# A change to a kernel

A Trainium2 kernel in raw Bass. Each change is traced through the code before it is run; then its result is given, and at the end why.

## The inputs

From the reference program:

~~~python
D_MODEL = 1024
BATCH = 1
SEQ = 256
DEPTH = 2
DEC_BATCH = 8
DEC_SEQ = 1
PAST_LEN = 2048
PAGE_SIZE = 128
POOL_WIDTH = D_MODEL // 2
POOL_WINDOWS = (2, 4, 8, 16)
POOL_GROUPS = len(POOL_WINDOWS)
POOL_GROUP_DIM = POOL_WIDTH // POOL_GROUPS
POOL_BUF = max(POOL_WINDOWS) - 1
RET_HEADS = 8
RET_HEAD_DIM = 64
RET_WIDTH = RET_HEADS * RET_HEAD_DIM
RET_CHUNK = 128
ROPE_THETA = 10000.0
MIX_WIDTH = POOL_WIDTH + RET_WIDTH
IN_WIDTH = POOL_WIDTH + 4 * RET_WIDTH
D_FF = 2816
N_EXPERTS = 8
TOP_K = 2
D_FF_EXPERT = 1408
N_DENSE = (DEPTH + 1) // 2
N_MOE = DEPTH // 2
PLE_DIM = 256
NORM_EPS = 1e-6
kernel_name = "hymba_pool_retention_moe_step"
_drawn_inputs = setup_inputs
def setup_inputs(seed: int = 0) -> dict:
    key = jax.random.key(seed)
    ks = jax.random.split(key, 24)
    f32 = jnp.float32
    nrm = lambda k, s, sc: jax.random.normal(k, s, f32) * sc
    return {
        "x_prompt": nrm(ks[0], (BATCH, SEQ, D_MODEL), 1.0),
        "x_sample": nrm(ks[1], (DEC_BATCH, DEC_SEQ, D_MODEL), 1.0),
        "state_pool": nrm(ks[2], (DEPTH, DEC_BATCH, POOL_BUF, POOL_WIDTH), 1.0),
        "state_ret": nrm(ks[3], (DEPTH, DEC_BATCH, RET_HEADS, RET_HEAD_DIM, RET_HEAD_DIM), 0.5),
        "p_prompt": nrm(ks[4], (DEPTH, BATCH, SEQ, PLE_DIM), 1.0),
        "p_sample": nrm(ks[5], (DEPTH, DEC_BATCH, DEC_SEQ, PLE_DIM), 1.0),
        "norm1": 1.0 + nrm(ks[6], (DEPTH, D_MODEL), 0.05),
        "w_in": nrm(ks[7], (DEPTH, D_MODEL, IN_WIDTH), D_MODEL ** -0.5),
        "w_pool": nrm(ks[8], (DEPTH, POOL_GROUPS, POOL_GROUP_DIM, POOL_GROUP_DIM), POOL_GROUP_DIM ** -0.5),
        "pool_scale": 1.0 + nrm(ks[9], (DEPTH, POOL_WIDTH), 0.1),
        "w_o": nrm(ks[10], (DEPTH, MIX_WIDTH, D_MODEL), MIX_WIDTH ** -0.5),
        "norm2": 1.0 + nrm(ks[11], (DEPTH, D_MODEL), 0.05),
        "ffn_w_gate": nrm(ks[12], (N_DENSE, D_MODEL, D_FF), D_MODEL ** -0.5),
        "ffn_w_up": nrm(ks[13], (N_DENSE, D_MODEL, D_FF), D_MODEL ** -0.5),
        "ffn_w_down": nrm(ks[14], (N_DENSE, D_FF, D_MODEL), D_FF ** -0.5),
        "moe_router": nrm(ks[15], (N_MOE, D_MODEL, N_EXPERTS), D_MODEL ** -0.5),
        "moe_w_gate": nrm(ks[16], (N_MOE, N_EXPERTS, D_MODEL, D_FF_EXPERT), D_MODEL ** -0.5),
        "moe_w_up": nrm(ks[17], (N_MOE, N_EXPERTS, D_MODEL, D_FF_EXPERT), D_MODEL ** -0.5),
        "moe_w_down": nrm(ks[18], (N_MOE, N_EXPERTS, D_FF_EXPERT, D_MODEL), D_FF_EXPERT ** -0.5),
        "w_ple": nrm(ks[19], (DEPTH, PLE_DIM, D_MODEL), PLE_DIM ** -0.5),
        "w_ple_gate": nrm(ks[20], (DEPTH, D_MODEL, D_MODEL), D_MODEL ** -0.5),
        "final_norm": 1.0 + nrm(ks[21], (D_MODEL,), 0.05),
    }
def setup_inputs(seed=0):
    import zlib
    import numpy as np
    out = dict(_drawn_inputs(seed))
    spreads = {}
    factors = {}
    for name, (base, spread) in spreads.items():
        noise = np.random.default_rng([zlib.crc32(name.encode()), seed]).standard_normal(out[name].shape)
        drawn = base * np.exp(spread * noise) if base else spread * noise
        out[name] = __import__('jax').numpy.asarray(drawn.astype(out[name].dtype))
    for name, factor in factors.items():
        out[name] = (out[name] * factor).astype(out[name].dtype)
    return out
~~~

## The kernel

This version passes the check below. Parts that the changes do not touch are left out, as marked.

~~~python
from contextlib import ExitStack
import numpy as np
import concourse.bass as bass
from concourse import mybir
F32 = mybir.dt.float32
F32R = mybir.dt.float32r
I32 = mybir.dt.int32
ALU = mybir.AluOpType
ACT = mybir.ActivationFunctionType
AX_X = mybir.AxisListType.X
P = 128
D = 1024
DC = D // P
NP = 256
NS = 8
T = NP + NS
DEPTH = 2
POOL_W = 512
PC = POOL_W // P
WINDOWS = (2, 4, 8, 16)
BUF = 15
HEADS, HD = 8, 64
RC = 512 // P
FF = 2816
NE = 8
FE = 1408
# ... lines 27 to 32 left out
PAD = 16
UNIT = 2048
AHEAD = 2
LOW_COLS, HIGH_COLS = 17408, 7168
LANDINGS = 16
# ... lines 38 to 44 stand in the diff
    CONST[_name] = (_at, _n)
    _at += _n
NCONST = _at
FIRST_CONST = P + 1
def constants():
    f = np.float32
    c = np.zeros((P, NCONST), f)
    def put(name, v):
        a, n = CONST[name]
# ... lines 54 to 66 stand in the diff
    put("hvar", np.where(heads == np.arange(HEADS)[None, None, :], f(1.0 / HD), f(0)))
    put("upper", np.where(p[:, None] < p[None, :], f(1), f(0)))
    half = HD // 2
    inv = f(10000.0) ** (-np.arange(half, dtype=f) / f(half))
# ... lines 71 to 77 stand in the diff
    dec = np.zeros((P, 2, RC, CH), f)
    for h in range(HEADS):
        dec[:, h % 2, h // 2] = np.where(rel >= 0, np.exp(log_g[h] * np.maximum(rel, 0)), 0)
    put("decay", dec)
    own = 2 * np.arange(RC)[None, :] + (p[:, None] // HD)
    put("xi", np.exp(log_g[own][:, :, None] * (i + 1)[None, None, :]).astype(f))
    put("zeta", np.exp(log_g[None, :] * (CH - 1 - i)[:, None]).astype(f))
# ... lines 85 to 94 left out
    put("wsel", wsel)
    put("iota", np.broadcast_to(np.arange(CAP, dtype=f), (P, CAP)))
    valid = np.ones((P, 3), f)
    valid[NS:, 2] = 0
    put("valid", valid)
    tokid = p[:, None] + P * np.arange(3)[None, :] + 1
    put("tokid", np.where(valid > 0, tokid, 0).astype(f))
# ... lines 102 to 113 stand in the diff
    h = np.arange(HEADS)[:, None, None]
    return (h == 2 * np.arange(RC)[None, :, None] + np.arange(P)[None, None, :] // HD).astype(np.float32)
Z_ORDER = ((512, "q"), (1024, "k"), (1536, "v"), (0, "u"), (2048, "g"))
W_IN = [("w_in", 0, DC, at + 256 * j, 256) for at, _ in Z_ORDER for j in range(2)]
# ... lines 118 to 125 left out
        for kind in ("gate", "up"):
# ... lines 127 to 149 left out
U_MIX, A_MIX, F_MIX = [0], [0], [0]
# ... lines 151 to 185 left out
def ring(sizes, room, fresh=-1):
    at, taken, out = 0, [], []
    for k, n in enumerate(sizes):
        if at + n > room or k == fresh:
            at = 0
        last = max((i for i, (a, b) in enumerate(taken) if a < at + n and at < b), default=-1)
# ... lines 192 to 198 left out
for _i, (_u, _n) in enumerate(LOADS):
# ... lines 200 to 235 left out
PARTS_AT = {0: 0, 1: 8, 2: 16, 3: 24, 5: 32}
SQUARES_AT = {1: 0, 3: 8, 4: 16, 6: 24}
# ... lines 238 to 249 stand in the diff
_at = 0
for _l in range(DEPTH):
    for _group in AFTER + [LAST[_l]]:
        for _s in _group:
            SIDE[_l, _s] = _at
            _at += 1
SIDE[DEPTH, "norm1"] = _at
# ... lines 257 to 275 left out
def program(nc, t):
    with ExitStack() as ctx:
        at = [16512]
        def place(name, shape, dt=F32, offset=None):
            n = 4 * int(np.prod(shape[1:]))
            if offset is None:
                offset = at[0]
                at[0] += (n + 31) // 32 * 32
            return nc.alloc_sbuf_tensor_at(name, list(shape), dt, offset=offset)
        def sem(name):
            return ctx.enter_context(nc.semaphore(name))
        const = place("const", [P, NCONST])
        low_at = at[0]
# ... lines 289 to 292 left out
        x_at, ple_at = at[0], at[0] + 8 * DC * T
        xh = place("xh", [P, DC, T], F32R)
# ... lines 295 to 301 stand in the diff
        sq = place("sq", [P, 2, T])
# ... lines 303 to 305 left out
        arena = at[0]
        qk = place("qk", [P, 2, RC, T])
        first = place("first", [P, DC, T], F32, arena)
        wsum_at = at[0]
        wsum = place("wsum", [P, PC, PAD + T])
        v = place("v", [P, RC, T], F32, wsum_at)
        sg = place("sg", [P, RC, T])
        upad = place("upad", [P, PC, PAD + T])
        sbd = place("sbd", [P, RC, P])
# ... lines 315 to 324 stand in the diff
        wpool = place("wpool", [P, PC, P])
        pin = place("pin", [P, 2, T])
        mix_at = at[0]
        mh = place("mh", [P, DC, T], F32R)
        ml = place("ml", [P, DC, T], F32R)
        assert at[0] <= 229344, at[0]
# ... lines 331 to 396 left out
        first_in, const_in, layer_in = sem("first_in"), sem("const_in"), sem("layer_in")
        first_hi, first_lo, first_sq, first_sums = sem("first_hi"), sem("first_lo"), sem("first_sq"), sem("first_sums")
        still = sem("still")
        pool_kept, state_out, y_out = sem("pool_kept"), sem("state_out"), sem("y_out")
        acc_full, acc_free = sem("acc_full"), sem("acc_free")
        side_full, side_free = sem("side_full"), sem("side_free")
        part_hi, part_lo, sq_ready, ss_added = sem("part_hi"), sem("part_lo"), sem("sq_ready"), sem("ss_added")
        std_ready = sem("std_ready")
        zeroed, cosed, roped, silu_g = sem("zeroed"), sem("cosed"), sem("roped"), sem("silu_g")
        s_decayed, s_ready, qm_ready = sem("s_decayed"), sem("s_ready"), sem("qm_ready")
        qxi_ready, wsummed, d_ready = sem("qxi_ready"), sem("wsummed"), sem("d_ready")
        osq_ready, og_ready, stdv_ready = sem("osq_ready"), sem("og_ready"), sem("stdv_ready")
        mix_hi, mix_lo = sem("mix_hi"), sem("mix_lo")
        silu_f, scaled_f, f_hi, f_lo = sem("silu_f"), sem("scaled_f"), sem("f_hi"), sem("f_lo")
        ple_hi, ple_lo, gate_ready, ge_ready = sem("ple_hi"), sem("ple_lo"), sem("gate_ready"), sem("ge_ready")
        upper_ready, moe_zeroed, hg_ready = sem("upper_ready"), sem("moe_zeroed"), sem("hg_ready")
        dm_ready, sig_ready, routed, rowstd = sem("dm_ready"), sem("sig_ready"), sem("routed"), sem("rowstd")
        xt_hi, y_ready, trow_in = sem("xt_hi"), sem("y_ready"), sem("trow_in")
        pick_ready, rgv_ready, rg_full, rg_ready = sem("pick_ready"), sem("rgv_ready"), sem("rg_full"), sem("rg_ready")
        ga_full, xe_hi, xe_lo = sem("ga_full"), sem("xe_hi"), sem("xe_lo")
        sgate_ready, hid_ready = sem("sgate_ready"), sem("hid_ready")
        tr_full, hh_ready, hl_ready = sem("tr_full"), sem("hh_ready"), sem("hl_ready")
        y_hi, y_lo, pickt_ready, sc_full, h_added = sem("y_hi"), sem("y_lo"), sem("pickt_ready"), sem("sc_full"), sem("h_added")
        over_ready = sem("over_ready")
        o_landed = [sem("o_landed0"), sem("o_landed1")]
        o_mean, o_std, o_norm = sem("o_mean"), sem("o_std"), sem("o_norm")
        o_used, o_silu, o_done, o_scaled = sem("o_used"), sem("o_silu"), sem("o_done"), sem("o_scaled")
# ... lines 424 to 434 stand in the diff
        def side_bank(l, name):
            return 7 if name == "over" else 4 + SIDE[l, name] % 4
# ... lines 437 to 439 left out
        def h_final(eng, stage, m):
# ... lines 441 to 443 left out
            else:
# ... lines 445 to 449 left out
                eng.wait_ge(acc_free, first + m + 1)
# ... lines 451 to 454 left out
        def unit_half(x, u, half, at=LOW_AT):
            n = COLS[u] // 2
            return x[:, at[u] + half * n:at[u] + (half + 1) * n]
        def unit_hi(u):
# ... lines 459 to 464 stand in the diff
            def __init__(self, half):
# ... lines 466 to 471 left out
        def _(sp):
# ... lines 473 to 490 left out
            def feed_forward():
                for half in range(2):
                    n = Count(half)
                    own = slice(half * FE, (half + 1) * FE)
# ... lines 495 to 544 left out
        def _(pe):
# ... lines 546 to 566 left out
            def first_pair(u):
                H = unit_hi(u).rearrange("p (k w) -> p k w", k=DC)
                L = unit_lo(u).rearrange("p (k w) -> p k w", k=DC)
                for half in range(2):
                    pe.wait_ge(lo_ready if half else first_lo, u + 1)
                    for k in range(4 * half, 4 * half + 4):
                        if u == 0:
                            pe.wait_ge(part_lo, k + 1)
                        for m in range(2):
                            own = slice(m * P, (m + 1) * P)
# ... lines 577 to 582 left out
            def four_chunks(u, n, before, norm):
                for first_row, rows in ((0, 6), (6, 2)):
                    for c in range(4):
# ... lines 586 to 590 left out
                        own = slice(c % 2 * P, (c % 2 + 1) * P)
# ... lines 592 to 621 left out
            def logits(chunks):
                i = SIDE[1, "lg"]
                pe.wait_ge(side_free, i - 3)
# ... lines 625 to 628 left out
            def side_step(l, name):
                i = SIDE[l, name]
                if i >= 4:
                    pe.wait_ge(side_free, i - 3)
                b = bank[side_bank(l, name)]
                if name in ("norm1", "norm2"):
                    pe.wait_ge(first_in, 16)
                    if l + i == 0:
                        for c in range(4):
                            pe.wait_ge(first_sums, c + 1)
                            mm = pe.matmul(b[:, 0:T], mean, first[:, 2 * c, :], start=(c == 0), stop=(c == 3))
                    elif l == DEPTH:
                        pe.wait_ge(ss_added, SQUARES_AT[6] + DC - 2)
                        pe.matmul(b[:, 0:T], mean, ssum[:, :], start=True, stop=False)
                        for m in (DC - 2, DC - 1):
                            pe.wait_ge(sq_ready, SQUARES_AT[6] + m + 1)
                            mm = pe.matmul(b[:, 0:T], mean, sq[:, m % 2, :], start=False, stop=(m == DC - 1))
# ... lines 646 to 676 stand in the diff
                elif name in ("S1", "S2"):
                    blk = int(name == "S2")
                    pe.wait_ge(side_free, SIDE[l, "vt1"] + 1)
# ... lines 680 to 682 left out
                elif name in ("o0", "o1"):
                    blk = int(name[1])
                    pe.wait_ge(side_free, max(SIDE[l, f"sc{blk}1"], SIDE[l, f"vt{blk}"]) + 1)
                    pe.wait_ge(zeroed, 5 * (l + 1))
                    if blk:
                        pe.wait_ge(side_free, SIDE[l, "S1"] + 1)
                        pe.wait_ge(qxi_ready, l + 1)
                    for c in range(RC):
                        out = b[:, c * CH:(c + 1) * CH]
                        vc = vpad[:, blk, c, :, :].rearrange("p a e -> p (a e)")
                        pe.matmul(out, vc[:, 0:P], sc[:, 0, c, :], start=True, stop=False)
# ... lines 694 to 707 stand in the diff
                            a = 2 * (s * RC + c)
                            mm = pe.matmul(b[0:HD, a:a + 2], S[:, s, c, :], qm[:, s, c, :], start=True, stop=True)
                elif name == "tail":
                    pe.wait_ge(acc_free, A_MIX[l] + 16)
                    for g in range(PC):
                        mm = pe.transpose(b[0:BUF + NS, g * P:(g + 1) * P], upad[:, g, PAD + NP - BUF:PAD + T], ident)
# ... lines 714 to 717 left out
                elif name[:2] == "mu":
                    pe.wait_ge(side_free, SIDE[l, "qS"] + 1)
# ... lines 720 to 725 left out
                elif name[:2] == "rb":
                    pe.wait_ge(side_free, SIDE[l, "va"] + 1)
# ... lines 728 to 798 left out
            def scatter(e, m):
# ... lines 800 to 806 left out
                own = slice(m * P, (m + 1) * P)
# ... lines 808 to 834 left out
            def down(e, i):
# ... lines 836 to 850 left out
                for half in range(2):
                    b = bank[y_bank(e) + half][0:CAP, :]
                    own = slice(half * 512, (half + 1) * 512)
# ... lines 854 to 935 left out
            for l in range(DEPTH):
# ... lines 937 to 948 left out
                for first_row in (0, PC):
# ... lines 950 to 952 left out
                    for m in range(4):
# ... lines 954 to 956 left out
                        own = slice(m % 2 * P, (m % 2 + 1) * P)
# ... lines 958 to 994 left out
        def _(act):
# ... lines 996 to 1063 left out
            def hid_hi(e, s, b):
                n = STEPS[s][1] // P
                at = hid_slot(e, 4 * s)
# ... lines 1067 to 1130 left out
            for l in range(DEPTH):
                for j in range(10):
# ... lines 1133 to 1135 left out
                    if j >= 8:
                        for c in range(2 * (j - 8), 2 * (j - 8) + 2):
                            act.wait_ge(acc_free, A_MIX[l] + 16 + c + 1)
                            act.activation(sg[:, c, :], sg[:, c, :], ACT.Silu).then_inc(silu_g, 1)
                for g in range(PC):
                    i = SIDE[l, f"wp{g}"]
                    act.wait_ge(side_full, i + 1)
                    act.activation(mh[:, g, :], bank[4 + i % 4][:, 0:T], ACT.Copy,
                                   scale=pscale[:, l, g:g + 1]).then_inc(mix_hi, 1)
                for c in range(RC):
                    act.wait_ge(side_free, SIDE[l, f"mu{c}"] + 1)
                    act.activation(osq[:, c, :], oc[:, c, :], ACT.Square).then_inc(osq_ready, 1)
                i = SIDE[l, "va"]
                act.wait_ge(side_full, i + 1)
                act.activation(rvar[:, :], bank[4 + i % 4][0:HEADS, 0:T], ACT.Sqrt, bias=C("eps", HEADS)).then_inc(stdv_ready, 1)
# ... lines 1151 to 1157 stand in the diff
                    if j < 3:
                        ahead(U_WO[l] + j)
# ... lines 1160 to 1162 left out
                    if l and j == 2:
                        act.wait_ge(state_out, 128)
                        act.activation(upperr[:, :], C("upper"), ACT.Copy).then_inc(upper_ready, 1)
                        for i in (0, 2, 4):
                            token_hi(i)
                if l == 0:
                    act.wait_ge(state_out, 64)
                if l:
                    for i in (1, 3, 5):
                        token_hi(i)
                    act.wait_ge(side_full, SIDE[1, "rt"] + 1)
                    act.wait_ge(moe_zeroed, 5)
                    b = bank[side_bank(1, "rt")]
                    act.activation(rs[:, 0:2], b[:, 0:2], ACT.Sqrt, bias=C("eps")).then_inc(rowstd, 1)
                    act.activation(rs[0:NS, 2:3], b[0:NS, 2:3], ACT.Sqrt, bias=C("eps", NS)).then_inc(rowstd, 1)
                    experts()
                    act.wait_ge(side_free, SIDE_MOE)
# ... lines 1180 to 1208 left out
        def _(dve):
            steps = 0
            def step(ins):
                nonlocal steps
                steps += 1
                ins.then_inc(dve_step, 1)
                dve.wait_ge(dve_step, steps)
# ... lines 1216 to 1230 left out
            def feed_forward():
                for half in range(2):
                    n = Count(half)
                    for i, (kind, c, w, a, full) in enumerate(PART):
# ... lines 1235 to 1237 left out
                        for m in range(w):
# ... lines 1239 to 1243 left out
                            if kind == "gate":
                                dve.tensor_tensor(tg[:, m, :], b, rstd[:, :], ALU.mult).then_inc(acc_free, 1)
                            elif kind == "up":
                                dve.wait_ge(scaled_f, n.hidden + (c + m + 1))
                                dve.tensor_tensor(hv[:, m, :], b, tg[:, m, :], ALU.mult).then_inc(acc_free, 1)
                            else:
                                dve.tensor_tensor(h[:, c, :], h[:, c, :], b, ALU.add).then_inc(acc_free, 1)
# ... lines 1251 to 1255 left out
            def side(l, name):
                dve.wait_ge(side_full, SIDE[l, name] + 1)
                return bank[side_bank(l, name)]
            def side_step(l, name):
                if name in ("norm1", "norm2"):
                    dve.wait_ge(std_ready, NORM_ORDER[l, name] + 1)
                    dve.reciprocal(rstd[:, :], rstd[:, :]).then_inc(side_free, 1)
# ... lines 1263 to 1276 stand in the diff
                                             C("zeta").unsqueeze(2).to_broadcast([P, HEADS, HD]), ALU.mult)
                elif name[:2] == "vt":
                    last = dve.tensor_copy(vpad[:, int(name[2]), :, 0:3:2, :],
                                           b[:, :].rearrange("p (c a e) -> p c a e", c=RC, a=2))
                elif name == "vs":
# ... lines 1282 to 1284 left out
                    last = dve.tensor_copy(vs2[32:32 + NS, :, :], src[:, :, 1, :])
                elif name[:2] == "sc":
                    hp = int(name[3])
                    last = dve.tensor_tensor(sc[:, hp, :, :], b[:, :].rearrange("p (c n) -> p c n", c=RC),
                                             decay[:, hp, :, :], ALU.mult)
                elif name == "win":
                    last = dve.tensor_tensor(wsum[:, :, PAD + NP:], b[:, 0:PC * NS].rearrange("p (g s) -> p g s", g=PC),
                                             upad[:, :, PAD + NP:], ALU.add)
                elif name == "S1":
                    dve.wait_ge(zeroed, 5 * (l + 1))
                    for hp in range(2):
                        rows = slice(hp * HD, (hp + 1) * HD)
                        last = dve.tensor_copy(sbd[rows, :, rows], b[rows, :].rearrange("p (c n) -> p c n", c=RC)[:, :, rows])
                elif name == "S2":
                    dve.wait_ge(side_free, SIDE[l, "S1"] + 1)
                    for hp in range(2):
                        rows = slice(hp * HD, (hp + 1) * HD)
                        decay_c = C("gchunk")[rows, :].unsqueeze(2).to_broadcast([HD, RC, HD])
                        step(dve.tensor_tensor(s2[rows, :, :], sbd[rows, :, rows], decay_c, ALU.mult))
                        last = dve.tensor_tensor(s2[rows, :, :], s2[rows, :, :],
                                                 b[rows, :].rearrange("p (c n) -> p c n", c=RC)[:, :, rows], ALU.add)
# ... lines 1306 to 1325 stand in the diff
                    dve.wait_ge(mix_hi, 8 * l + g + 1)
                    last = dve.scalar_tensor_tensor(out=ml[:, g, :], in0=b[:, 0:T], scalar=pscale[:, l, g:g + 1],
                                                    in1=mh[:, g, :].bitcast(F32), op0=ALU.mult, op1=ALU.subtract)
                elif name[:2] == "mu":
                    c = int(name[2])
                    if c == 0:
                        dve.wait_ge(side_free, SIDE[l, "qS"] + 1)
                    last = dve.tensor_tensor(oc[:, c, :], o[:, c, :], b[:, 0:T], ALU.subtract)
                elif name == "va":
                    dve.wait_ge(stdv_ready, l + 1)
                    last = dve.reciprocal(rvar[:, :], rvar[:, :])
                elif name[:2] == "rb":
                    c = int(name[2])
                    dve.wait_ge(og_ready, RC * l + c + 1)
                    dve.tensor_tensor(og[:, c, :], og[:, c, :], b[:, 0:T], ALU.mult).then_inc(side_free, 1)
                    if c:
# ... lines 1342 to 1347 stand in the diff
                                  ALU.subtract).then_inc(mix_lo, 1)
            def z_chunk(l, c):
                n = A_MIX[l] + c
                chunk_full(dve, n)
                part, i = divmod(c, 4)
                dst = (qk[:, 0, i, :], qk[:, 1, i, :], v[:, i, :], upad[:, i, PAD:PAD + T], sg[:, i, :])[part]
                if part == 1:
                    dve.scalar_tensor_tensor(out=dst, in0=bank[n % 4][:, 0:T], scalar=float(HD) ** -0.5, in1=rstd[:, :],
                                             op0=ALU.mult, op1=ALU.mult).then_inc(acc_free, 1)
                else:
                    dve.tensor_tensor(dst, bank[n % 4][:, 0:T], rstd[:, :], ALU.mult).then_inc(acc_free, 1)
            def pool_diff(l, g):
                dve.wait_ge(wsummed, PC * l + g + 1)
                dve.wait_ge(side_free, SIDE[l, "win"] + 1)
                early = C("early").rearrange("p (g n) -> p g n", g=PC)[:, g, :]
                step(dve.tensor_tensor(wsum[:, g, PAD:2 * PAD], wsum[:, g, PAD:2 * PAD], early, ALU.mult))
                dve.scalar_tensor_tensor(out=wsum[:, g, PAD:], in0=wsum[:, g, PAD:], scalar=1.0 / WINDOWS[g],
                                         in1=upad[:, g, PAD:], op0=ALU.mult, op1=ALU.subtract).then_inc(d_ready, 1)
# ... lines 1366 to 1381 left out
            def bc(x):
# ... lines 1383 to 1390 left out
            def route():
# ... lines 1392 to 1395 left out
                for j, w in BLK:
                    last = dve.tensor_copy(r["lg"][0:w, j, :], b[0:w, j * NE:(j + 1) * NE])
# ... lines 1398 to 1471 left out
            def hid_lo(e, s, b):
                n = STEPS[s][1] // P
                at = hid_slot(e, 4 * s)
# ... lines 1475 to 1486 left out
            def y_out_lo(e):
                if e < BY_DMA:
                    return
                for half in range(2):
                    own = slice(half * 512, (half + 1) * 512)
# ... lines 1492 to 1545 left out
            def over_expert(e):
# ... lines 1547 to 1552 left out
                for m in range(DC):
                    dve.wait_ge(o_used, e * OVER_PE + (EC + m + 2))
                    dve.tensor_tensor(osg[:, :], bank[0][:, 0:T], orow[:, :], ALU.mult).then_inc(o_scaled, 1)
                    dve.wait_ge(o_scaled, e * DC + (m + 1))
                    dve.tensor_tensor(h[:, m, :], h[:, m, :], osg[:, :], ALU.add).then_inc(o_done, 1)
# ... lines 1558 to 1568 left out
            for l in range(DEPTH):
                for j in range(10):
                    ahead(U_MIX[l] + j)
                    if j == 0:
                        side_step(l, "norm1")
                    for c in (2 * j, 2 * j + 1):
                        z_chunk(l, c)
# ... lines 1576 to 1587 stand in the diff
                    side_step(l, name)
# ... lines 1589 to 1591 left out
                for j in range(4):
                    if j < 3:
                        ahead(U_WO[l] + j)
                    for m in (2 * j, 2 * j + 1):
                        add_h(A_WO[l] + m, m)
                        if l:
                            dve.wait_ge(acc_free, A_WO[1] + m + 1)
                            dve.tensor_scalar(hg[:, m, :], h[:, m, :], gains[:, 3, m:m + 1], None, ALU.mult).then_inc(hg_ready, 1)
                    if l and j == 2:
                        dve.wait_ge(state_out, 128)
# ... lines 1602 to 1647 left out
        def _(pool):
            steps = 0
            def step(ins):
                nonlocal steps
                steps += 1
                ins.then_inc(pool_step, 1)
                pool.wait_ge(pool_step, steps)
# ... lines 1655 to 1686 left out
            def experts():
                pool.wait_ge(ga_full, STEPS_IN)
                for j, w in BLK:
                    pool.wait_ge(unit_used, U_FF[1] + 4 * (j + 2))
                    pool.tensor_tensor(xt[:, j, :], xth[:, j, :].bitcast(F32), xtl[:, j, :].bitcast(F32), ALU.add).then_inc(xt_free, 1)
# ... lines 1692 to 1702 left out
            for m in range(5):
                pool.wait_ge(x_in[m // 2], 16)
                pool.tensor_tensor(first[:, m, :], h[:, m, :], h[:, m, :], ALU.mult).then_inc(pool_step, 1)
                steps += 1
            pool.wait_ge(pool_step, steps)
            for m in range(0, DC, 2):
                if m >= 4:
                    pool.wait_ge(first_sq, m // 2 * 2 - 3)
                pool.tensor_tensor(first[:, m, :], first[:, m, :], first[:, m + 1, :], ALU.add).then_inc(first_sums, 1)
# ... lines 1712 to 1721 stand in the diff
                pool.memset(sbd[:, :, :], 0.0).then_inc(zeroed, 1)
                pool.memset(vpad[:, :, :, 1, :], 0.0).then_inc(zeroed, 1)
# ... lines 1724 to 1750 stand in the diff
                    src, width = upad[:, g, :], 1
                    to_tmp = g % 2 == 1
                    while width < WINDOWS[g]:
                        dst = wtmp if to_tmp else wsum[:, g, :]
                        a = 2 * width - 1
                        ins = pool.tensor_tensor(dst[:, a:PAD + NP], src[:, a:PAD + NP], src[:, a - width:PAD + NP - width],
                                                 ALU.add)
                        width *= 2
                        if width == WINDOWS[g]:
                            ins.then_inc(wsummed, 1)
                            pool.wait_ge(wsummed, PC * l + g + 1)
# ... lines 1762 to 1770 stand in the diff
                pool.dma_start(t["new_pool_sample"][l][:, BUF - 1, :], utail[BUF:BUF + NS, :]).then_inc(state_out, 16)
                for c in range(RC):
                    pool.wait_ge(side_free, SIDE[l, f"mu{c}"] + 1)
                    pool.wait_ge(silu_g, RC * (l + 1))
                    pool.tensor_tensor(og[:, c, :], oc[:, c, :], sg[:, c, :], ALU.mult).then_inc(og_ready, 1)
                if l:
                    pool.wait_ge(state_out, 128)
# ... lines 1778 to 1784 left out
                    pool.dma_start(summed[0:T, :], t["zeros"]).then_inc(sum_clear, 16)
                square_sum(4 if l else 1)
                if l == 0:
                    pool.wait_ge(side_free, SIDE[0, "norm2"] + 1)
# ... lines 1789 to 1794 left out
            pool.wait_ge(state_out, 128)
# ... lines 1796 to 1798 left out
def kernel(**inputs):
# ... lines 1800 to 1807 left out
    arrays = {
        "x": columns(a["x_prompt"], a["x_sample"], D),
        "p": np.ascontiguousarray(np.stack([columns(a["p_prompt"][l], a["p_sample"][l], PLE) for l in range(DEPTH)], 1)),
# ... lines 1811 to 1817 stand in the diff
    }
    for name in ("state_pool", "state_ret", "w_in", "w_pool", "w_o", "ffn_w_gate", "ffn_w_up", "ffn_w_down",
# ... lines 1820 to 1822 left out
    t = {k: nc.dram_tensor(f"in_{k}", list(x.shape), F32, kind="ExternalInput").ap() for k, x in arrays.items()}
# ... lines 1824 to 1829 left out
~~~

## The check

Each version is built for the chip and then run in the instruction-level simulator with its race detector on. The run must end, and the outputs must be finite and agree with the reference within bounds. A version can fail by a data race, a semaphore race, a deadlock, NaN or inf, wrong values, a read of memory that it has not written, or a refusal by the build. The simulator fills memory that was never written with NaN and refuses most reads of bytes that still belong to an earlier tile.

## Change 1, to the kernel above

~~~diff
--- before.py
+++ after.py
@@ -38,7 +38,7 @@
 LOOK = 5632
 CONST = {}
 _at = 0
-for _name, _n in (("mean", P), ("eps", 1), ("ident", P), ("rot", P), ("hmean", P), ("upper", P), ("gap", 7),
+for _name, _n in (("mean", P), ("eps", 1), ("ident", P), ("hmean", P), ("upper", P), ("gap", 7),
                   ("cos", T), ("sin", T), ("decay", 2 * RC * CH), ("xi", RC * CH), ("zeta", HEADS),
                   ("gchunk", RC), ("gamma", RC), ("early", PC * PAD), ("wsel", PC * NS),
                   ("iota", CAP), ("tie", NE), ("valid", 3), ("tokid", 3), ("hvar", RC * HEADS)):
@@ -54,13 +54,6 @@
         c[:v.shape[0], a:a + n] = v.reshape(v.shape[0], n)
     p = np.arange(P)
     put("ident", np.eye(P, dtype=f))
-    rot = np.zeros((P, P), f)
-    for m in range(P):
-        if m % HD < HD // 2:
-            rot[m + HD // 2, m] = -1.0
-        else:
-            rot[m - HD // 2, m] = 1.0
-    put("rot", rot)
     put("mean", np.full((P, P), 1.0 / D, f))
     put("hmean", np.where(p[:, None] // HD == p[None, :] // HD, f(1.0 / HD), f(0)))
     heads = 2 * np.arange(RC)[None, :, None] + p[:, None, None] // HD
@@ -71,7 +64,7 @@
     pos = np.concatenate([np.arange(NP), np.full(NS, PAST)]).astype(f)
     ang = (pos[None, :] * inv[p % half][:, None]).astype(f)
     put("cos", np.cos(ang).astype(f))
-    put("sin", np.sin(ang).astype(f))
+    put("sin", (np.sin(ang) * np.where(p % HD < half, -1, 1)[:, None]).astype(f))
     log_g = np.log1p(-np.power(f(2), -5 - np.arange(HEADS, dtype=f))).astype(f)
     i = np.arange(CH, dtype=f)
     rel = i[None, :] - i[:, None]
@@ -102,12 +95,6 @@
     put("tie", np.broadcast_to(NE - np.arange(NE, dtype=f), (P, NE)))
     put("eps", np.full((P, 1), EPS, f))
     return c
-def sample_rows():
-    z = np.zeros((64, NS, P), np.float32)
-    for b in range(NS):
-        z[b, b, 0:HD] = 1
-        z[32 + b, b, HD:P] = 1
-    return z
 def token_row():
     return np.ascontiguousarray(np.broadcast_to(np.arange(1, T + 1, dtype=np.float32), (P, T)))
 def head_rows():
@@ -238,12 +225,14 @@
 GAIN = {0: 0, 1: 2, 3: 1}
 NORM_STAGE = {(0, "norm2"): 1, (1, "norm1"): 3, (2, "norm1"): 6}
 NORM_ORDER = {(0, "norm1"): 0} | {k: i + 1 for i, k in enumerate(NORM_STAGE)}
-AFTER = [["norm1"], [], [f"rq{c}" for c in range(RC)], [], [f"rk{c}" for c in range(RC)],
-         ["kt0", "kt1", "sc00", "sc01"],
-         ["vt0", "vt1", "vs", "o0"], ["sc10", "sc11", "bc0", "bc1", "bc2", "bc3"],
+AFTER = [["norm1"], [], [], [], [], [],
+         ["vs", "vt0", "vt1", "sc00", "sc01"],
+         ["o0", "kt0", "kt1", "sc10", "sc11"],
          ["S1", "S2", "win", "tail", "o1"],
          ["qS", "wp0", "wp1", "wp2", "wp3"] + [f"mu{c}" for c in range(RC)],
          ["va"] + [f"rb{c}" for c in range(RC)]]
+ROPE_AFTER = {4: 0, 5: 1}
+KV_AFTER = 7
 LAST = (["norm2"], ["tr0", "tr2", "tr4", "lg", "tr1", "lt", "tr3", "tr5", "rt", "pos", "over"])
 TOKEN_ORDER = (0, 2, 4, 1, 3, 5)
 SIDE = {}
@@ -295,7 +284,6 @@
         xl = place("xl", [P, DC, T], F32R)
         ph = place("ph", [P, 2, T], F32R)
         pl = place("pl", [P, 2, T], F32R)
-        selb = place("selb", [64, NS, P], F32, ple_at)
         gains = place("gains", [P, 5, DC])
         pscale = place("pscale", [P, DEPTH, PC])
         ssum = place("ssum", [P, T])
@@ -315,10 +303,9 @@
         o = place("o", [P, RC, T])
         S = place("S", [P, NS, RC, HD])
         kv_at = at[0]
-        kv = place("kv", [P, 2, 2, RC, HD])
-        rt = place("rt", [P, 2, T], F32, kv_at)
+        vb = [place("vb0", [P, NS // 2, RC, HD], F32, ple_at), place("vb1", [P, NS // 2, RC, HD])]
         buf = place("buf", [NS * BUF, POOL_W])
-        utail = place("utail", [BUF + NS, POOL_W], F32, kv_at)
+        utail = place("utail", [BUF + NS, POOL_W], F32, at[0] - 4 * POOL_W)
         s2 = place("s2", [P, RC, HD])
         vs2 = place("vs2", [64, RC, HD])
         qm = place("qm", [P, NS, RC, 2])
@@ -424,11 +411,13 @@
         xt_out, xg_in, rows_ready = sem("xt_out"), [sem("xg_in0"), sem("xg_in1")], sem("rows_ready")
         sum_clear, sum_added, sum_in = sem("sum_clear"), sem("sum_added"), sem("sum_in")
         xt_free = sem("xt_free")
+        swapped, v_out, vb_in = [sem("swapped0"), sem("swapped1")], sem("v_out"), [sem("vb_in0"), sem("vb_in1")]
+        kv_ready = sem("kv_ready")
         dve_step, pool_step = sem("dve_step"), sem("pool_step")
         def C(name, rows=P):
             a, n = CONST[name]
             return const[0:rows, a:a + n]
-        ident, rot, mean = C("ident"), C("rot"), C("mean")
+        ident, mean = C("ident"), C("mean")
         decay = C("decay").rearrange("p (a c n) -> p a c n", a=2, c=RC)
         xi = C("xi").rearrange("p (c n) -> p c n", c=RC)
         wsel = C("wsel", NS * BUF).rearrange("p (g b) -> p g b", g=PC)
@@ -459,6 +448,7 @@
             return whi[:, HIGH_AT[u]:HIGH_AT[u] + COLS[u]]
         tokens = nc.dram_tensor("tokens", [T, D], F32, kind="Internal").ap()
         summed = nc.dram_tensor("summed", [SPARE, D], F32, kind="Internal").ap()
+        v_rows = nc.dram_tensor("v_rows", [2, NS, RC * HD], F32, kind="Internal").ap()
         def y_bank(e):
             return 4 if e == NE - 1 else 6
         class Count:
@@ -646,31 +636,29 @@
                     else:
                         pe.wait_ge(ss_added, SQUARES_AT[NORM_STAGE[l, name]] + DC)
                         mm = pe.matmul(b[:, 0:T], mean, ssum[:, :], start=True, stop=True)
-                elif name[:2] in ("rq", "rk"):
-                    a, c = int(name[1] == "k"), int(name[2])
-                    pe.wait_ge(const_in, 64)
-                    pe.wait_ge(acc_free, A_MIX[l] + 4 * a + c + 1)
-                    mm = pe.matmul(b[:, 0:T], rot, qk[:, a, c, :], start=True, stop=True)
                 elif name[:2] in ("kt", "vt"):
                     blk = int(name[2])
                     if name[0] == "k":
-                        pe.wait_ge(roped, 8 * (l + 1))
+                        pe.wait_ge(roped, 2 * (l + 1))
                     else:
                         pe.wait_ge(acc_free, A_MIX[l] + 12)
                     for c in range(RC):
                         src = qk[:, 1, c, :] if name[0] == "k" else v[:, c, :]
                         mm = pe.transpose(b[:, c * P:(c + 1) * P], src[:, blk * CH:(blk + 1) * CH], ident)
                 elif name == "vs":
+                    pe.wait_ge(const_in, 64)
+                    pe.wait_ge(acc_free, A_MIX[l] + 12)
                     for c in range(RC):
                         mm = pe.transpose(b[0:NS, c * P:(c + 1) * P], v[:, c, NP:T], ident)
                 elif name[:2] == "sc":
                     blk, hp = int(name[2]) * CH, int(name[3])
                     rows = slice(hp * HD, (hp + 1) * HD)
+                    pe.wait_ge(roped, 2 * (l + 1))
                     for c in range(RC):
                         mm = pe.matmul(b[:, c * CH:(c + 1) * CH], qk[rows, 1, c, blk:blk + CH],
                                        qk[rows, 0, c, blk:blk + CH], start=True, stop=True)
                 elif name == "win":
-                    pe.wait_ge(layer_in, 80 * (l + 1))
+                    pe.wait_ge(layer_in, 64 * (l + 1))
                     for g in range(PC):
                         mm = pe.matmul(b[:, g * NS:(g + 1) * NS], buf[:, g * P:(g + 1) * P], wsel[:, g, :],
                                        start=True, stop=True)
@@ -694,14 +682,8 @@
                         mm = pe.matmul(out, vc[:, HD:HD + P], sc[:, 1, c, :], start=False, stop=not blk)
                         if blk:
                             mm = pe.matmul(out, sbd[:, c, :], qxi[:, c, :], start=False, stop=True)
-                elif name[:2] == "bc":
-                    pe.wait_ge(side_free, SIDE[l, "vs"] + 1)
-                    pe.wait_ge(layer_in, 80 * (l + 1))
-                    for a in range(2):
-                        mm = pe.matmul(b[:, a * 256:(a + 1) * 256], selb[:, 2 * int(name[2]) + a, :],
-                                       vs2[:, :, :].rearrange("p c e -> p (c e)"), start=True, stop=True)
                 elif name == "qS":
-                    pe.wait_ge(s_ready, 4 * (l + 1))
+                    pe.wait_ge(s_ready, 2 * (l + 1))
                     pe.wait_ge(qm_ready, 2 * (l + 1))
                     for s in range(NS):
                         for c in range(RC):
@@ -1151,7 +1133,7 @@
                 for c in range(RC):
                     act.wait_ge(side_free, SIDE[l, f"rb{c}"] + 1)
                     act.activation(mh[:, PC + c, :], og[:, c, :], ACT.Copy).then_inc(mix_hi, 1)
-                act.wait_ge(side_free, SIDE[l, "bc3"] + 1)
+                act.wait_ge(s_ready, 2 * (l + 1))
                 act.activation(ph[:, :, :].rearrange("p a n -> p (a n)"), pin[:, :, :].rearrange("p a n -> p (a n)"),
                                ACT.Copy).then_inc(ple_hi, 1)
                 for j in range(4):
@@ -1263,14 +1245,6 @@
                     dve.wait_ge(side_free, SIDE[l, name] + 1)
                     return
                 b = side(l, name)
-                if name[:2] in ("rq", "rk"):
-                    a, c = int(name[1] == "k"), int(name[2])
-                    i = SIDE[l, name]
-                    dve.tensor_tensor(rt[:, c % 2, :], b[:, 0:T], C("sin"), ALU.mult).then_inc(side_free, 1)
-                    dve.wait_ge(side_free, i + 1)
-                    dve.wait_ge(cosed, 8 * l + 4 * a + c + 1)
-                    dve.tensor_tensor(qk[:, a, c, :], qk[:, a, c, :], rt[:, c % 2, :], ALU.add).then_inc(roped, 1)
-                    return
                 if name[:2] == "kt":
                     last = dve.tensor_tensor(kz[:, int(name[2]), :].rearrange("p (a d) -> p a d", a=HEADS),
                                              b[:, :].rearrange("p (a d) -> p a d", a=HEADS),
@@ -1306,20 +1280,11 @@
                 elif name in ("o0", "o1"):
                     a = int(name[1]) * CH
                     last = dve.tensor_copy(o[:, :, a:a + CH], b[:, :].rearrange("p (c n) -> p c n", c=RC))
-                elif name[:2] == "bc":
-                    i = int(name[2])
-                    if i >= 2:
-                        dve.wait_ge(s_ready, 4 * l + i - 1)
-                    k = qk[:, 1, :, NP + 2 * i:NP + 2 * i + 2].rearrange("p c s -> p s c")
-                    last = dve.tensor_tensor(kv[:, i % 2, :, :, :],
-                                             b[:, :].rearrange("p (s c e) -> p s c e", s=2, c=RC),
-                                             k.unsqueeze(3).to_broadcast([P, 2, RC, HD]), ALU.mult)
                 elif name == "qS":
                     src = b[0:HD, 0:2 * NS * RC].rearrange("p (s c a) -> p a c s", s=NS, c=RC)
                     dve.tensor_copy(o[0:HD, :, NP:T], src[:, 0, :, :])
                     last = dve.tensor_copy(o[HD:P, :, NP:T], src[:, 1, :, :])
                 elif name == "tail":
-                    dve.wait_ge(s_ready, 4 * (l + 1))
                     last = dve.tensor_copy(utail[:, :], b[0:BUF + NS, :])
                 elif name[:2] == "wp":
                     g = int(name[2])
@@ -1342,6 +1307,17 @@
                         mix_part(l, c - 1)
                     return
                 last.then_inc(side_free, 1)
+            def rope(l, a):
+                qs = (sg, o)[a]
+                dve.wait_ge(swapped[a], 64 * (l + 1))
+                step(dve.tensor_tensor(qs[:, :, :], qs[:, :, :], C("sin").unsqueeze(1).to_broadcast([P, RC, T]), ALU.mult))
+                dve.wait_ge(cosed, 2 * l + a + 1)
+                dve.tensor_tensor(qk[:, a, :, :], qk[:, a, :, :], qs[:, :, :], ALU.add).then_inc(roped, 1)
+            def outer(l, half):
+                k = qk[:, 1, :, NP + 4 * half:NP + 4 * half + 4].rearrange("p c s -> p s c")
+                dve.wait_ge(vb_in[half], 32 * (l + 1))
+                dve.tensor_tensor(vb[half][:, :, :, :], vb[half][:, :, :, :], k.unsqueeze(3).to_broadcast([P, 4, RC, HD]),
+                                  ALU.mult).then_inc(kv_ready, 1)
             def mix_part(l, c):
                 dve.wait_ge(mix_hi, 8 * l + PC + c + 1)
                 dve.tensor_tensor(ml[:, PC + c, :], og[:, c, :], mh[:, PC + c, :].bitcast(F32),
@@ -1576,12 +1552,18 @@
                     for name in AFTER[j]:
                         if name == "norm1":
                             continue
-                        if name in ("rq0", "wp0"):
+                        if name == "wp0":
                             dve.wait_ge(const_in, 64)
                         if name == "wp0":
                             for g in range(PC):
                                 pool_diff(l, g)
                         side_step(l, name)
+                    if j in ROPE_AFTER:
+                        dve.wait_ge(const_in, 64)
+                        rope(l, ROPE_AFTER[j])
+                    if j == KV_AFTER:
+                        for half in range(2):
+                            outer(l, half)
                     if j == 6:
                         dve.tensor_tensor(qxi[:, :, :], qk[:, 0, :, CH:2 * CH], xi, ALU.mult).then_inc(qxi_ready, 1)
                 for name in AFTER[10]:
@@ -1712,10 +1694,10 @@
             for l in range(DEPTH):
                 if l:
                     pool.wait_ge(acc_free, A_MIX[l])
+                    pool.wait_ge(state_out, 64)
                 pool.dma_start(S[:, :, :, :], t["state_ret"][l].rearrange("s (c a) d e -> (a d) s c e", a=2)).then_inc(layer_in, 16)
                 pool.dma_start(buf[:, :], t["state_pool"][l].rearrange("s r w -> (s r) w")).then_inc(layer_in, 16)
                 pool.dma_start(wpool[:, :, :], t["w_pool"][l].rearrange("g c d -> c g d")).then_inc(layer_in, 16)
-                pool.dma_start(selb[:, :, :], t["selb"]).then_inc(layer_in, 16)
                 pool.dma_start(pin[:, :, :], t["p"][:, l, :, :]).then_inc(layer_in, 16)
                 pool.dma_start(t["new_pool_sample"][l][:, 0:BUF - 1, :], t["state_pool"][l][:, 1:BUF, :]).then_inc(pool_kept, 16)
                 pool.memset(upad[:, :, 0:PAD], 0.0).then_inc(zeroed, 1)
@@ -1724,27 +1706,38 @@
                 pool.memset(vs2[:, :, :], 0.0).then_inc(zeroed, 1)
                 pool.memset(qm[:, :, :, :], 0.0).then_inc(zeroed, 1)
                 pool.wait_ge(const_in, 64)
-                for a, name in enumerate(("rq", "rk")):
-                    for c in range(RC):
-                        pool.wait_ge(side_full, SIDE[l, f"{name}{c}"] + 1)
-                        pool.tensor_tensor(qk[:, a, c, :], qk[:, a, c, :], C("cos"), ALU.mult).then_inc(cosed, 1)
-                pool.wait_ge(roped, 8 * l + 4)
+                for a in range(2):
+                    pool.wait_ge(acc_free, A_MIX[l] + 4 * a + 4)
+                    qs = (sg, o)[a]
+                    for row in range(0, P, 32):
+                        other = row + 32 if row % HD == 0 else row - 32
+                        pool.dma_start(qs[row:row + 32, :, :].rearrange("p c n -> p (c n)"),
+                                       qk[other:other + 32, a, :, :].rearrange("p c n -> p (c n)")).then_inc(swapped[a], 16)
+                for a in range(2):
+                    pool.wait_ge(swapped[a], 64 * (l + 1))
+                    pool.tensor_tensor(qk[:, a, :, :], qk[:, a, :, :], C("cos").unsqueeze(1).to_broadcast([P, RC, T]),
+                                       ALU.mult).then_inc(cosed, 1)
+                pool.wait_ge(roped, 2 * l + 1)
                 pool.wait_ge(zeroed, 5 * (l + 1))
-                pool.wait_ge(cosed, 8 * (l + 1))
+                pool.wait_ge(cosed, 2 * (l + 1))
                 for a in range(2):
                     rows = slice(a * HD, (a + 1) * HD)
                     pool.tensor_copy(qm[rows, :, :, a], qk[rows, 0, :, NP:T].rearrange("p c s -> p s c")).then_inc(qm_ready, 1)
                     pool.wait_ge(qm_ready, 2 * l + a + 1)
-                pool.wait_ge(layer_in, 80 * (l + 1))
+                pool.wait_ge(layer_in, 64 * (l + 1))
                 pool.tensor_tensor(S[:, :, :, :], S[:, :, :, :],
                                    C("gamma").unsqueeze(1).unsqueeze(3).to_broadcast([P, NS, RC, HD]),
                                    ALU.mult).then_inc(s_decayed, 1)
-                pool.wait_ge(s_decayed, l + 1)
-                for i in range(4):
-                    pool.wait_ge(side_free, SIDE[l, f"bc{i}"] + 1)
-                    pool.tensor_tensor(S[:, 2 * i:2 * i + 2, :, :], S[:, 2 * i:2 * i + 2, :, :], kv[:, i % 2, :, :, :],
-                                       ALU.add).then_inc(s_ready, 1)
-                pool.wait_ge(side_full, SIDE[l, "vs"] + 1)
+                pool.wait_ge(side_free, SIDE[l, "vs"] + 1)
+                for a in range(2):
+                    pool.dma_start(v_rows[a], vs2[32 * a:32 * a + NS, :, :].rearrange("p c e -> p (c e)")).then_inc(v_out, 16)
+                pool.wait_ge(v_out, 32 * (l + 1))
+                for half in range(2):
+                    for a in range(2):
+                        pool.dma_start(vb[half][a * HD:(a + 1) * HD, :, :, :].rearrange("p s c e -> p (s c e)"),
+                                       v_rows[a, 4 * half:4 * half + 4].rearrange("s x -> (s x)").partition_broadcast(HD)
+                                       ).then_inc(vb_in[half], 16)
+                pool.wait_ge(side_full, SIDE[l, "vt1"] + 1)
                 wtmp = sq[:, :, :].rearrange("p a n -> p (a n)")
                 pool.wait_ge(acc_free, A_MIX[l] + 16)
                 for g in range(PC):
@@ -1762,9 +1755,14 @@
                         else:
                             step(ins)
                         src, to_tmp = dst, not to_tmp
+                pool.wait_ge(s_decayed, l + 1)
+                for half in range(2):
+                    pool.wait_ge(kv_ready, 2 * l + half + 1)
+                    own = slice(4 * half, 4 * half + 4)
+                    pool.tensor_tensor(S[:, own, :, :], S[:, own, :, :], vb[half][:, :, :, :], ALU.add).then_inc(s_ready, 1)
                 pool.wait_ge(side_free, SIDE[l, "S2"] + 1)
                 pool.dma_start(t["new_ret_prompt"][l, 0].rearrange("(c a) d e -> (a d) c e", a=2), s2[:, :, :]).then_inc(state_out, 16)
-                pool.wait_ge(s_ready, 4 * (l + 1))
+                pool.wait_ge(s_ready, 2 * (l + 1))
                 pool.dma_start(t["new_ret_sample"][l].rearrange("s (c a) d e -> (a d) s c e", a=2), S[:, :, :, :]).then_inc(state_out, 16)
                 pool.wait_ge(side_free, SIDE[l, "tail"] + 1)
                 pool.dma_start(t["new_pool_prompt"][l, 0], utail[0:BUF, :]).then_inc(state_out, 16)
@@ -1811,7 +1809,6 @@
         "gains": by_partition(np.concatenate([a["norm1"], a["norm2"], a["final_norm"][None]])),
         "pscale": by_partition(a["pool_scale"]),
         "const": constants(),
-        "selb": sample_rows(),
         "hrow": head_rows(),
         "trow": token_row(),
         "zeros": np.zeros((T, D), np.float32),
~~~

### Trace

1. The hunks, in order.
- The CONST table and `constants()` lose `rot`; `sin` gains a sign; `sample_rows` goes.
- AFTER loses the eight `rq`/`rk` and four `bc` steps and is reordered. `ROPE_AFTER` and `KV_AFTER` appear.
- `selb`, `kv` and `rt` go. `vb0` sits at `ple_at`, `vb1` at `kv_at`, and `utail` at `at[0] - 4 * POOL_W`.
- New semaphores: `swapped` (2), `v_out`, `vb_in` (2), `kv_ready`. New DRAM tensor: `v_rows`.
- PE: `roped` is counted to 2 per layer, `layer_in` to 64, `s_ready` to 2; `vs` and `sc` gain waits.
- ACT waits on `s_ready` before writing `ph`.
- DVE gains `rope` and `outer`, and `tail` loses a wait.
- Pool gains a `state_out` wait, eight swap DMAs, two larger cos products, v staging through DRAM and two S additions.
- The host array `selb` goes.

2. Rotation values. The old matrix gave out[m] = -q[m+32] when m%64 < 32, otherwise q[m-32]. The new copy gives row 0..31 the source 32..63, row 32..63 the source 0..31, and the same again at 64 and 96. `np.where(p % HD < half, -1, 1)` puts the minus on rows with p%64 < 32. The result is q·cos + swap·(±sin), equal to the old one. The slices start at quadrant boundaries, and each row is RC*T = 1056 contiguous floats on both sides, so no later dimension steps partitions.

3. Swap ordering, a=0, layer 0. Pool waits `acc_free, A_MIX[l] + 4`, so chunks 0..3 of `qk[:, 0]` have been written. Four DMAs of 16 make 64, the value both `rope` and Pool await. Pool's in-place cos product follows that wait, so it cannot overwrite the source early. With a=1 the wait is +8, met after j=3. Each `swapped` semaphore is awaited only at its full total, which the Trainium skill requires before DMA data counts as landed.

4. Do `sg` and `o` still hold live data at that point? In layer 0, `sg` is first written by z chunks at j=8, and `rope(l, 0)` is over at j=4. `o` is written by `o0` at j=7, and `rope(l, 1)` is at j=5. The add's read of `o` ends before `roped` rises, and DVE's wait for `sc00` in step 6 passes through PE's `roped` wait. In layer 1 the swap follows `acc_free` of chunk 3, which DVE reaches after layer 0's `mu`, `rb` and everything built on them. Pool's read of `sg` was confirmed through `og_ready`. This closes for the printed users.

5. Inside `rope`: the sin product is passed through `step`, which waits for completion, and then `cosed, 2*l + a + 1` orders Pool's cos write before the add. Operands are [P, 4, 264] with cos or sin broadcast over c, all in SBUF. Pool's `cosed` increments come in order a=0, a=1, giving 1,2 then 3,4. Those products need the swaps, `acc_free` +8 and Pool's earlier `const_in` wait; DVE first waits at j=4, after chunk 9. There is no cycle.

6. Readers of roped data. PE `sc` and `kt` wait `roped, 2*(l+1)`. Pool's `qm` copy waits `2*l+1`, which means a=0. Is DVE's own `qxi` read at j=6 ordered? It follows `side(l, "sc00")`, whose matmul waited for both `roped` increments. `outer` at j=7 follows the same wait. The same-engine read-after-write is thus covered by a semaphore chain.

7. The reorder: `S1` waits only for `vt1` in its printed line, and the `kt` steps now come after `vt1`. Could PE read `kz` before DVE writes it? Layer 0 indices: norm1 0, vs 1, vt0 2, vt1 3, sc00 4, sc01 5, o0 6, kt0 7, kt1 8, sc10 9, sc11 10, S1 11, S2 12, win 13, tail 14, o1 15. The general wait `side_free, i - 3` gives S1 a wait for 8, exactly kt0's increment, and S2 a wait for 9, exactly kt1's. S1 uses block 0 and S2 block 1 (`blk = int(name == "S2")`). Layer 1 has the same offsets. The margin is zero but the order holds.

8. The other `side` users. `o0` waits for max(sc01, vt0), `o1` for sc11 plus S1 and `qxi_ready`. Twelve steps left each layer, a multiple of four, so every surviving layer-end step keeps its `4 + i % 4` bank. `vs` now waits `const_in, 64` before `ident` and A_MIX+12 before `v`. `vt` follows it on PE. DVE takes `const_in` at j=4, before its zeta and decay uses.

9. v staging. Pool waits `side_free` of `vs`, writes eight rows from partitions 0 and 32 to `v_rows`, and waits `v_out, 32*(l+1)` before the reading DMAs. This is the wait the Trainium skill's DMA page asks for when a DMA reads what another wrote. Each half receives two DMAs, 32 counts. The source [4, 256] flattens to 1024 values repeated on 64 partitions; the destination is 4*4*64 = 1024. `outer` multiplies by k as [P, 4, RC, HD], giving k[(a d), c, s] times v[s, c, a, e], the required product. A repeated source is allowed. In layer 1, reuse of `v_rows` and `vs2` follows the earlier `v_out` wait and `kv_ready`, which implies `vb_in`.

10. Overlays. `ph` and `pl` each take 2*264*4 = 2112 bytes, 4224 together; `vb0` takes 4096. ACT writes `ph` only after `s_ready, 2*(l+1)`, when both S additions have read `vb`. Pool's earlier `layer_in` wait also carries `pin` to ACT. The line writing `pl` is not printed; its input `ph` comes after the same wait. `vb1` takes the old `kv` size of 4096 bytes. `const` shrinks by 512 bytes, so room does not tighten.

11. `utail` now starts at `buf`. In layer 0, DVE handles `win` before `tail`, so PE has finished reading `buf`. For layer 1 the buffer is reloaded by DMA; are the `utail` output DMAs complete? Four outputs of 16 make 64, and the new `pool.wait_ge(state_out, 64)` stands before the load. That also covers S. Removing the `s_ready` wait from `tail` is sound, since `utail` no longer shares bytes with the k·v product.

12. `wsum` over `v`: Pool waits `side_full` of vt1, the last PE reader of `v` since `vs` and vt0 precede it. `layer_in` now has four DMAs per layer, matching 64.

13. Cycle test: DVE j=7 `outer` needs Pool's broadcast, which needs `vs` from j=6. Pool's window sums need A_MIX+16, given by DVE before `outer`. Pool's additions then need `kv_ready`; `qS` at j=9 needs `s_ready`. `s2` output needs only DVE j=8. No wait points backwards. The left-out PE loop decides where AFTER entries are issued; nothing printed conflicts with it.

14. Weighing: no printed fault remains. The riskiest new access is PE's read of `kz` in S1 and S2 after the reorder, closed exactly by `pe.wait_ge(side_free, i - 3)`. Next is `utail` over `buf`, closed by the `state_out` wait. What remains uncertain is left-out aliases of `sg` and `o`, now written earlier in layer 1. The expectation is that the version passes.

Verdict before the run: it passes the check (chance of passing: 83 in 100).

### Result

The version passed the check.

## Why change 1 passed

A near version failed with a data race:

~~~text
RaceCondition: Single-core race (core 0)
WRITE(wsum_67) without proper synchronization with prior op READ(v_68) which is PE instruction #431, but this WRITE is only synchronized with PE instructions through #418.
Prior Instruction I-1189 :  PE Matmult wait:S[acc_free]>=12 out=[dt.float32@bank4_set:[[512, 128], [1, 128]]] in=[dt.float32@const_49_set+129:[[2838, 128], [1, 128]], dt.float32@v_68_set+128:[[1056, 128], [1, 128]]] start_tensor_calc=True stop_tensor_calc=True is_transpose=True tile_size=(128, 128) tile_position=(0, 0) 
[cut]
~~~

From that version to this one:

~~~diff
--- before.py
+++ after.py
@@ -227,6 +227,6 @@
 NORM_ORDER = {(0, "norm1"): 0} | {k: i + 1 for i, k in enumerate(NORM_STAGE)}
 AFTER = [["norm1"], [], [], [], [], [],
-         ["vs", "kt0", "vt0", "sc00", "sc01"],
-         ["o0", "kt1", "vt1", "sc10", "sc11"],
+         ["vs", "vt0", "vt1", "sc00", "sc01"],
+         ["o0", "kt0", "kt1", "sc10", "sc11"],
          ["S1", "S2", "win", "tail", "o1"],
          ["qS", "wp0", "wp1", "wp2", "wp3"] + [f"mu{c}" for c in range(RC)],
@@ -654,4 +654,5 @@
                     blk, hp = int(name[2]) * CH, int(name[3])
                     rows = slice(hp * HD, (hp + 1) * HD)
+                    pe.wait_ge(roped, 2 * (l + 1))
                     for c in range(RC):
                         mm = pe.matmul(b[:, c * CH:(c + 1) * CH], qk[rows, 1, c, blk:blk + CH],
@@ -1737,4 +1738,5 @@
                                        v_rows[a, 4 * half:4 * half + 4].rearrange("s x -> (s x)").partition_broadcast(HD)
                                        ).then_inc(vb_in[half], 16)
+                pool.wait_ge(side_full, SIDE[l, "vt1"] + 1)
                 wtmp = sq[:, :, :].rearrange("p a n -> p (a n)")
                 pool.wait_ge(acc_free, A_MIX[l] + 16)
~~~

The place most easily broken is the overlay `v = place("v", [P, RC, T], F32, wsum_at)`: Pool's window sums write `wsum` over `v`, so every PE transpose of `v` must be finished first.

In the near version `vt1` stood in `AFTER[7]`, at index 8, bank 4 + 8 % 4 = 4. The message's read has bank 4, offset `v_68_set+128` (block 1) and a wait for `acc_free` >= 12. It is therefore layer 0's `vt1`, chunk 0. Pool, the likely writer, waited for `vs` and `A_MIX[l] + 16`. DVE gives that count in z_chunk 15 at j=7, before it handles `AFTER[7]`, so neither wait covered `vt1`. The message says the write was ordered only through PE #418, short of #431.

This version has `pool.wait_ge(side_full, SIDE[l, "vt1"] + 1)` before the sums. The move of `vt1` to `AFTER[6]` gives a second path: DVE waits for its `side_full` before freeing chunks 14 and 15. Either alone likely suffices (not run). The first kernel waited for `vs`, which then followed `vt1` on PE.

The deciding rule, from the code and the message, is that an overlay write needs a wait reaching the last reader of the old name when that reader is on another engine.

On a chip. No chip run of this version is shown, and a pass in the simulator leaves that open.

The trace in hindsight. The forecast was right, and step 12 decided it: it names the `side_full` wait for `vt1` and the PE order `vs`, `vt0`, `vt1`. Step 14 nevertheless ranks `kz` in `S1` and `S2` as the riskiest access; the near run points to `wsum` over `v`.

One statement is false. Step 4 says "`sg` is first written by z chunks at j=8", but the swap DMAs write `sg` after `acc_free` +4.

Recounted and sound: indices 1 to 15 with `kt0` 7 and `kt1` 8, `vb` 4096 bytes, four `layer_in` and four `state_out` DMAs.

Steps 4, 10 and 13 lean in part on left-out lines (other users of `sg` and `o`, the `pl` write, the PE loop). The pass settles those doubts for the simulator only.

To carry over. When steps are reordered and one tile is laid over another, find the last reader of the old tile in the new order and check that the writer's wait reaches that reader, directly or through another engine that waited for it.
